# A change to a kernel

A Trainium2 kernel in Tile for eight cores. Each change is traced through the code before it is run; then its result is given, and at the end why.

## The inputs

From the reference program:

~~~python
D_MODEL = 2048
BATCH = 1
SEQ = 256
DEPTH = 1
CHUNK = 64
N_MIXERS = 2
EPS = 1e-6
GLA_HEADS = 4
GLA_KEY_WIDTH = D_MODEL // 2
GLA_VAL_WIDTH = D_MODEL
GLA_DK = GLA_KEY_WIDTH // GLA_HEADS
GLA_DV = GLA_VAL_WIDTH // GLA_HEADS
GLA_GATE_RANK = 16
GLA_GATE_TEMP = 16.0
GLA_IN_WIDTH = 2 * GLA_KEY_WIDTH + 2 * GLA_VAL_WIDTH + GLA_GATE_RANK
S5_WIDTH = D_MODEL // 2
S5_GROUP = 16
S5_GROUPS = S5_WIDTH // S5_GROUP
S5_STATE = 64
S5_DT_MIN = 1e-3
S5_DT_MAX = 1e-1
S5_EIG_CLIP = -1e-4
MLP_HIDDEN = 4 * D_MODEL
kernel_name = "hybrid_gla_s5_stream_block"
~~~

The reference program's inputs, by name, type and shape, before any split over the cores:

~~~text
x: bfloat16 [1, 256, 2048]
gla_norm: bfloat16 [1, 2048]
gla_w_in: bfloat16 [1, 2048, 6160]
gla_w_gate_up: bfloat16 [1, 16, 1024]
gla_b_gate: bfloat16 [1, 1024]
gla_o_norm: bfloat16 [1, 512]
gla_w_out: bfloat16 [1, 2048, 2048]
s5_norm: bfloat16 [0, 2048]
s5_w_in: bfloat16 [0, 2048, 1024]
s5_lam_re: bfloat16 [0, 64, 64]
s5_lam_im: bfloat16 [0, 64, 64]
s5_log_dt: bfloat16 [0, 64]
s5_b_re: bfloat16 [0, 64, 64, 16]
s5_b_im: bfloat16 [0, 64, 64, 16]
s5_c_re: bfloat16 [0, 64, 16, 64]
s5_c_im: bfloat16 [0, 64, 16, 64]
s5_d: bfloat16 [0, 1024]
s5_w_out: bfloat16 [0, 1024, 4096]
mlp_norm: bfloat16 [1, 2048]
mlp_w_up: bfloat16 [1, 2048, 8192]
mlp_w_down: bfloat16 [1, 8192, 2048]
final_norm: bfloat16 [2048]
~~~

## The kernel

This version passes the check below.

~~~python
import concourse.bass as bass
from concourse import mybir
from concourse.kernels.custom_comms.operand import DstId, remote_transfer
from concourse.replica_groups import PhysicalAddress, get_dma_mask_from_physical, logical_to_physical_core_id
BF = mybir.dt.bfloat16
F32 = mybir.dt.float32
AF = mybir.ActivationFunctionType
ALU = mybir.AluOpType
ET = mybir.EngineType
EIGHT = ("core_a", "core_b", "hbm")
HEAD = ("core_a", "core_b")
EPS = 1e-6
LN16 = 2.772588722239781
D = 2048
NP = 4
W = 256 // NP
def input_shard_spec():
    return {
        "gla_w_gate_up": (None, None, HEAD),
        "gla_b_gate": (None, HEAD),
        "gla_o_norm": (None, "hbm"),
        "gla_w_out": (None, None, EIGHT),
        "mlp_norm": (None, EIGHT),
        "mlp_w_up": (None, None, EIGHT),
        "mlp_w_down": (None, EIGHT, None),
        "final_norm": (EIGHT,),
    }
def kernel(tc, ins, outs):
    nc = tc.nc
    G = [list(range(8))]
    PE, V, A, P, SP = nc.tensor, nc.vector, nc.scalar, nc.gpsimd, nc.sync
    with tc.sbuf_pool(name="sb", bufs=1) as sb, tc.psum_pool(name="ps", bufs=8) as ps:
        def tile(shape, dt, name, bufs=None):
            if bufs is None:
                return sb.tile(shape, dt, name=name)
            return sb.tile(shape, dt, name=name, tag=name.rstrip("0123456789_"), bufs=bufs)
        def bank(name):
            return ps.tile([128, 512], F32, name=name, tag="bank")
        def behind(inst, gate):
            if gate is not None:
                tc.add_manual_dep(
                    inst.ins, gate.ins.name,
                    mybir.DependencyInfo(mybir.DependencyClass.Sync, mybir.DependencyReason.DATA), reason="gate",
                )
        every_z = [tile([128, 8, 129], F32, f"every_z{t}") for t in range(2)]
        every_h = [tile([128, 8, 129], F32, f"every_h{t}") for t in range(2)]
        recv = [[tile([128, 8, W], BF, f"recv{t}_{n}") for n in range(NP)] for t in range(2)]
        peer = [tile([128, 256], BF, f"peer{t}") for t in range(2)]
        every_f = [tile([128, 8, 132], F32, f"every_f{t}") for t in range(2)]
        flat = peer + every_z + every_h + every_f + recv[0] + recv[1]
        with tc.collective(
            replica_groups=G, shared_outs=[x[:] for x in flat], sems=10 + 2 * NP
        ) as cc, tc.manual_schedule():
            sems = list(cc.sems)
            def gather(dst, src, pattern):
                s = sems.pop()
                inc = cc.remote_dma_broadcast_einops(dst[:], src, remote_sem=s, repeat=pattern)
                cc.wait_inc(s, inc, acquire=[dst[:]])
            def scatter(dst, src, pattern):
                s = sems.pop()
                inc = cc.remote_dma_broadcast_einops(dst[:], src, remote_sem=s, rearrange=pattern)
                cc.wait_inc(s, inc, acquire=[dst[:]])
            x_sb = [tile([128, D], BF, f"big{t}", 2) for t in range(2)]
            ws = tile([128, 16, 256], BF, "ws")
            wg = tile([128, 16, 16], BF, "wg")
            wv = tile([128, 16, 256], BF, "wv")
            wr = tile([128, 16, 256], BF, "wr")
            wo = tile([128, 16, 256], BF, "wo")
            wu = tile([128, 16, 1024], BF, "wu")
            wd = tile([128, 8, 2048], BF, "wd")
            gvec = tile([16, 128], BF, "gvec")
            vecs = tile([4, 128], BF, "vecs")
            wgu = tile([17, 256], BF, "wgu")
            fin = tile([128, 256], BF, "fin")
            x = ins["x"]
            A.dma_start(out=gvec[:], in_=ins["gla_norm"][0, :].rearrange("(k p) -> k p", p=128))
            A.preload_act_table_set("natural_log_exp_and_others")
            A.dma_start(out=wgu[0:16, :], in_=ins["gla_w_gate_up"][0])
            A.dma_start(out=wgu[16:17, :], in_=ins["gla_b_gate"][:, :])
            A.dma_start(out=vecs[0:2, :], in_=ins["mlp_norm"][0, :].rearrange("(k p) -> k p", p=128))
            A.dma_start(out=vecs[2:4, :], in_=ins["gla_o_norm"][0, :].rearrange("(k p) -> k p", p=128))
            for i in range(2):
                cs = slice(1024 * i, 1024 * i + 1024)
                SP.dma_start(out=x_sb[0][:, cs], in_=x[0, 0:128, cs])
            win = ins["gla_w_in"][0].rearrange("(k p) c -> p k c", p=128)
            SP.dma_start(out=wg[:], in_=win[:, :, 6144:6160])
            SP.dma_start(out=x_sb[1][:], in_=x[0, 128:256, :])
            pid = SP.partition_id()
            soff = SP.snap((pid // 2) * 256 + ((pid % 2) * (-1024) + 1024))
            voff = SP.snap(pid * 256)
            def load_win(w, off, halves=(0, 1), gate=None):
                for i in halves:
                    ks = slice(8 * i, 8 * i + 8)
                    behind(SP.dma_start(out=w[:, ks, :], in_=win[:, ks, bass.ds(off, 256)]), gate)
            load_win(ws, soff)
            load_win(wv, voff + 2048)
            load_win(wr, voff + 4096, (0,))
            wov = ins["gla_w_out"][0].rearrange("(k p) c -> p k c", p=128)
            def load_wo(i, gate=None):
                ks = slice(8 * i, 8 * i + 8)
                behind(SP.dma_start(out=wo[:, ks, :], in_=wov[:, ks, :]), gate)
            wuv = ins["mlp_w_up"][0].rearrange("(k p) c -> p k c", p=128)
            wdv = ins["mlp_w_down"][0].rearrange("(k p) c -> p k c", p=128)
            def load_wu(c, i, gate=None):
                ks, cs = slice(8 * i, 8 * i + 8), slice(c * 256, c * 256 + 256)
                behind(SP.dma_start(out=wu[:, ks, cs], in_=wuv[:, ks, cs]), gate)
            def load_wd(m, gate=None):
                behind(SP.dma_start(out=wd[:, m, :], in_=wdv[:, m, :]), gate)
            ident = tile([128, 128], BF, "ident")
            ones = tile([128, 512], BF, "ones")
            suf = tile([128, 128], BF, "suf")
            ind = tile([128, 2], BF, "ind")
            eps = tile([128, 1], F32, "eps")
            V.memset(ones[:], 1.0)
            pv = V.partition_id()
            odd = V.snap(pv % 2)
            even = V.snap(1 - pv % 2)
            col = V.snap(pv * 256)
            even_p = P.snap(1 - P.partition_id() % 2)
            V.memset(eps[:], EPS)
            P.affine_select(out=ident[:], in_=ones[:, 0:128], pattern=[[-1, 128]], compare_op=ALU.is_equal, fill=0.0, base=0, channel_multiplier=1)
            P.affine_select(out=suf[:], in_=ones[:, 0:128], pattern=[[-1, 128]], compare_op=ALU.is_gt, fill=0.0, base=0, channel_multiplier=1)
            P.memset(suf[64:128, 0:64], 0.0)
            P.memset(ind[:], 0.0)
            P.memset(ind[0:64, 0:1], 1.0)
            P.memset(ind[64:128, 1:2], 1.0)
            table = tile([128, 2, 2], F32, "table")
            P.memset(table[:, 0, 0:1], 1.0 / 16.0)
            P.memset(table[:, 0, 1:2], 0.0)
            P.memset(table[:, 1, 0:1], 0.0)
            P.memset(table[:, 1, 1:2], -LN16)
            sel = tile([128, 1, 2], F32, "sel")
            V.tensor_copy(sel[:], table[:, bass.ds(odd, 1), :])
            nh = [0]
            def heat(n):
                nh[0] += 1
                b = bank(f"heat{nh[0]}")
                for i in range(n):
                    PE.matmul(b[:], lhsT=ones[:, 0:128], rhs=ones[:], start=True, stop=True)
            heat(4)
            def rstd(out, ms, power=-0.5, scale=1.0, name="r"):
                l = tile([128, out.shape[1]], F32, f"ln_{name}")
                A.activation(l[:], ms, AF.Ln, bias=eps[:], scale=scale)
                return A.activation(out, l[:], AF.Exp, scale=power)
            def columns(src, n, name):
                b = bank(f"{name}p")
                bb = b[:].bitcast(BF)
                PE.transpose(bb[:, 0:n], src[:], ident[0:n, 0:n])
                o = tile([128, n], F32, name)
                V.tensor_copy(o[:], bb[:, 0:n])
                return o
            gcol = columns(gvec, 16, "gcol")
            xT = [tile([128, 16, 128], BF, f"xT{t}") for t in range(2)]
            rs1, bc = [None] * 2, [None] * 2
            tbs = {}
            def turn(t, hh):
                tb = bank(f"tp{t}{hh}")
                tbv = tb[:].bitcast(BF).rearrange("p (k q) -> p k q", k=8)
                for k in range(8):
                    kk = hh * 8 + k
                    PE.transpose(tbv[:, k, :], x_sb[t][:, kk * 128 : kk * 128 + 128], ident[:])
                tbs[t, hh] = tbv
            def evac(t, a, b):
                hh, n = a // 8, b - a
                V.tensor_tensor(
                    xT[t][:, a:b, :], tbs[t, hh][:, a - 8 * hh : b - 8 * hh, :],
                    gcol[:, a:b].unsqueeze(2).to_broadcast([128, n, 128]), ALU.mult,
                )
            msx = [tile([128, 2], F32, f"msx{t}") for t in range(2)]
            def square(t, i):
                junk = tile([128, 1024], BF, f"junk{t}{i}", 1)
                A.activation(junk[:], x_sb[t][:, 1024 * i : 1024 * i + 1024], AF.Square, scale=float(D) ** -0.5, accum_out=msx[t][:, i : i + 1])
            def stat(t):
                ms = tile([128, 1], F32, f"ms{t}")
                P.tensor_tensor(ms[:], msx[t][:, 0:1], msx[t][:, 1:2], ALU.add)
                rs1[t] = tile([128, 1], F32, f"rs1_{t}")
                rstd(rs1[t][:], ms[:], name=f"x{t}")
            dh, dl = {}, {}
            def rows1(t):
                dh[t] = tile([128, 128], BF, f"dh{t}")
                dl[t] = tile([128, 128], BF, f"dl{t}")
                V.tensor_scalar(dh[t][:], ident[:], rs1[t][:], None, ALU.mult)
                V.scalar_tensor_tensor(dl[t][:], ident[:], rs1[t][:], dh[t][:], ALU.mult, ALU.subtract)
            def rows2(t):
                b = bank(f"bc{t}")
                PE.matmul(b[:, 0:128], lhsT=ones[:, 0:128], rhs=dh[t][:], start=True, stop=False)
                PE.matmul(b[:, 0:128], lhsT=ones[:, 0:128], rhs=dl[t][:], start=False, stop=True)
                bc[t] = tile([128, 128], F32, f"bc{t}")
                A.activation(bc[t][:], b[:, 0:128], AF.Copy)
            def proj(t, w, n, name, b=None, ks=range(16)):
                b = b or bank(name)
                for k in ks:
                    PE.matmul(b[:, 0:n], lhsT=xT[t][:, k, :], rhs=w[:, k, :], start=(k == 0), stop=(k == 15))
                return b
            def projT(t, w, j, ks=range(16), b=None):
                b = b or bank(f"pr{t}{j}")
                for k in ks:
                    PE.matmul(b[:, 0:128], lhsT=w[:, k, j * 128 : j * 128 + 128], rhs=xT[t][:, k, :], start=(k == 0), stop=(k == 15))
                return b[:, 0:128]
            vS, la = [None] * 2, [None] * 2
            msgk = [tile([128, 256], BF, f"msgk{t}") for t in range(2)]
            pair_cols = [tile([128, 2, 256], BF, f"pair{t}") for t in range(2)]
            qT, dec, fac = [None] * 2, [None] * 2, [None] * 2
            glTs = [tile([17, 128], BF, f"glTs{t}") for t in range(2)]
            for t in range(2):
                P.memset(glTs[t][:], 1.0)
            def gates1(t, b=None):
                b = b or proj(t, wg, 16, f"pg{t}")
                gl = tile([128, 16], BF, f"gl{t}")
                A.activation(gl[:], b[:, 0:16], AF.Copy, scale=rs1[t][:])
                return gl
            def gates2(t, gl):
                tb = bank(f"glT{t}")
                tbb = tb[:].bitcast(BF)
                PE.transpose(tbb[0:16, 0:128], gl[:], ident[:])
                glT = glTs[t]
                V.tensor_copy(glT[0:16, :], tbb[0:16, 0:128])
                return glT
            us, es = {}, {}
            def gates3a(t, glT):
                u = bank(f"u{t}")
                PE.matmul(u[:, 0:256], lhsT=glT[:], rhs=wgu[:], start=True, stop=True)
                us[t] = u
            def gates3b(t):
                u = us[t]
                e = tile([128, 256], F32, f"e{t}")
                A.activation(e[:], u[:, 0:256], AF.Abs)
                A.activation(e[:], e[:], AF.Exp, scale=-1.0)
                A.activation(e[:], e[:], AF.Ln, bias=1.0)
                es[t] = e
            def gates3c(t):
                u, e = us[t], es[t]
                la[t] = tile([128, 256], BF, f"la{t}")
                V.scalar_tensor_tensor(la[t][:], u[:, 0:256], 0.0, e[:], ALU.min, ALU.subtract)
            def gates4(t):
                s = bank(f"s{t}")
                PE.matmul(s[:, 0:256], lhsT=suf[:], rhs=la[t][:], start=True, stop=True)
                for j in range(2):
                    PE.matmul(s[:, 256 + 2 * j : 258 + 2 * j], lhsT=la[t][:, j * 128 : j * 128 + 128], rhs=ind[:], start=True, stop=True)
                fac[t] = tile([128, 256], F32, f"fac{t}")
                A.activation(fac[t][:], s[:, 0:256], AF.Exp, scale=sel[:, 0, 0:1], bias=sel[:, 0, 1:2])
                dec[t] = tile([128, 4], F32, f"dec{t}")
                A.activation(dec[t][:], s[:, 256:260], AF.Exp, scale=1.0 / 16.0)
            def send_k(t, b):
                last = V.scalar_tensor_tensor(msgk[t][:], b[:, 0:256], rs1[t][:], fac[t][:], ALU.mult, ALU.mult)
                V.tensor_copy(pair_cols[t][:, bass.ds(odd, 1), :], msgk[t][:].unsqueeze(1))
                return last
            def swap(t):
                sem = sems.pop()
                for arm in tc.SwitchCoreId([ET.Pool], n=128):
                    here = arm.pa.phys
                    there = logical_to_physical_core_id(arm.logical ^ 1, arm.node_id_4, trn_type="TRN2")
                    pa = PhysicalAddress.from_phys(there)
                    mask = get_dma_mask_from_physical(here, there)
                    engines = [e for e in range(16) if mask >> e & 1][:8]
                    cc.remote_dma_fused([
                        remote_transfer(
                            dst_ids=[DstId(rid=pa.rid, pnc=pa.pnc)], dma_engine_mask=sum(1 << e for e in engines),
                            remote_sem=sem.sem, src=msgk[t][:], dst=peer[t][:],
                        )
                    ])
                cc.wait_inc(sem, 8, acquire=[peer[t][:]])
            def fetch(t, eng=V):
                where = even if eng is V else even_p
                eng.tensor_copy(pair_cols[t][:, bass.ds(where, 1), :], peer[t][:].unsqueeze(1))
            tbq = {}
            def turn_q(t):
                tb = bank(f"qT{t}")
                tbv = tb[:].bitcast(BF)[:, 0:256].rearrange("p (j q) -> p j q", j=2)
                for j in range(2):
                    PE.transpose(tbv[:, j, :], pair_cols[t][:, 1, j * 128 : j * 128 + 128], ident[:])
                tbq[t] = tbv
            def keep_q(t):
                qT[t] = tile([128, 2, 128], BF, f"qT{t}")
                A.activation(qT[t][:], tbq[t], AF.Copy)
            def values(t, b):
                vS[t] = tile([128, 256], BF, f"v{t}")
                return A.activation(vS[t][:], b[:, 0:256], AF.Copy, scale=rs1[t][:])
            sh, se = {}, {}
            def silu1(t, bv, j):
                h = tile([128, 128], F32, f"sh{t}{j}")
                e = tile([128, 128], F32, f"se{t}{j}")
                V.tensor_tensor(h[:], bv, bc[t][:], ALU.mult)
                V.tensor_scalar(e[:], h[:], -40.0, None, ALU.max)
                sh[t, j], se[t, j] = h, e
            def sigmoid(t, js):
                for j in js:
                    A.activation(se[t, j][:], se[t, j][:], AF.Exp, scale=-1.0)
                for j in js:
                    A.activation(se[t, j][:], se[t, j][:], AF.Ln, bias=1.0)
                for j in js:
                    A.activation(se[t, j][:], se[t, j][:], AF.Exp, scale=-1.0)
            def sig(t, j, stage):
                bias, scale = ((0.0, -1.0), (1.0, 1.0), (0.0, -1.0))[stage]
                A.activation(se[t, j][:], se[t, j][:], (AF.Exp, AF.Ln, AF.Exp)[stage], bias=bias, scale=scale)
            wz = {}
            def weigh(t, j):
                wz[t, j] = tile([128, 128], F32, f"wz{t}{j}")
                V.scalar_tensor_tensor(wz[t, j][:], sh[t, j][:], vcol[:, 2 + j : 3 + j], oTs[t][:, j, :], ALU.mult, ALU.mult)
            states = {}
            msgz, o2, oTs = [None] * 2, [None] * 2, [None] * 2
            pbs = {}
            def outer(t):
                for c in range(2):
                    rws = slice(64 * c, 64 * c + 64)
                    pb = bank(f"pb{t}{c}")
                    for j in range(2):
                        PE.matmul(pb[:, j * 256 : j * 256 + 256], lhsT=pair_cols[t][rws, 0, j * 128 : j * 128 + 128], rhs=vS[t][rws, :], start=True, stop=True)
                    pbs[t, c] = pb
            def accumulate(t, c, js=(0, 1)):
                pb = pbs[t, c]
                if (t, c) == (0, 0):
                    S = tile([128, 2, 256], BF, f"S{t}{c}")
                    A.activation(S[:], pb[:].rearrange("p (j v) -> p j v", j=2), AF.Copy)
                    states[t, c] = S
                    return
                if 0 in js:
                    states[t, c] = tile([128, 2, 256], BF, f"S{t}{c}")
                before = states[(t, c - 1) if c else (t - 1, 1)]
                for j in js:
                    V.scalar_tensor_tensor(
                        states[t, c][:, j, :], before[:, j, :], dec[t][:, 2 * j + c : 2 * j + c + 1],
                        pb[:, j * 256 : j * 256 + 256], ALU.mult, ALU.add,
                    )
            oQs = {}
            P11 = tile([128, 2, 256], BF, "P11")
            qd = tile([128, 2, 64], BF, "qd")
            def tail_terms():
                A.activation(P11[:], pbs[1, 1][:].rearrange("p (j v) -> p j v", j=2), AF.Copy)
                for j in range(2):
                    V.tensor_scalar(qd[:, j, :], qT[1][:, j, 64:128], dec[1][:, 2 * j + 1 : 2 * j + 2], None, ALU.mult)
            def gla_tail():
                for dst in (oTs[1], oQs[1]):
                    for jj in range(2):
                        terms = [(P11, j, qT[1][:, j, 64:128]) for j in range(2)] + [(states[1, 0], j, qd[:, j, :]) for j in range(2)]
                        for i, (S, j, q) in enumerate(terms):
                            PE.matmul(
                                dst[:, jj, 64:128], lhsT=S[:, j, jj * 128 : jj * 128 + 128], rhs=q,
                                start=(i == 0), stop=(i == 3),
                            )
            def gla(t, c):
                if c == 0:
                    oTs[t] = bank(f"oT{t}")[:, 0:256].rearrange("p (j q) -> p j q", j=2)
                    oQs[t] = bank(f"oQ{t}")[:, 0:256].rearrange("p (j q) -> p j q", j=2)
                rws = slice(64 * c, 64 * c + 64)
                for dst in (oTs[t], oQs[t]):
                    for jj in range(2):
                        for j in range(2):
                            PE.matmul(
                                dst[:, jj, rws], lhsT=states[t, c][:, j, jj * 128 : jj * 128 + 128], rhs=qT[t][:, j, rws],
                                start=(j == 0), stop=(j == 1),
                            )
            def moment1(t):
                msgz[t] = tile([128, 129], F32, f"msgz{t}")
                o2[t] = tile([128, 2, 128], BF, f"o2{t}")
                A.activation(o2[t][:], oQs[t], AF.Square)
            def moment2(t):
                sp = bank(f"sp{t}")
                for j in range(2):
                    PE.matmul(sp[:, 0:1], lhsT=o2[t][:, j, :], rhs=ones[:, 0:1], start=(j == 0), stop=(j == 1))
                return A.activation(msgz[t][:, 128:129], sp[:, 0:1], AF.Copy)
            def blend(t, j):
                return V.tensor_tensor(msgz[t][:, j * 64 : j * 64 + 64].bitcast(BF), wz[t, j][:], se[t, j][:], ALU.mult)
            def send_z(t):
                gather(every_z[t], msgz[t][:], "R p f -> S p R f")
            h1 = [None] * 2
            hb = [None] * 2
            msgh = [None] * 2
            late = {}
            rhs_ = {}
            def wout1(t):
                szv = every_z[t][:, :, 128:129].rearrange("p (h two) o -> p h (two o)", two=2)
                ssh = tile([128, 4], F32, f"ssh{t}")
                V.tensor_tensor(ssh[:], szv[:, :, 0], szv[:, :, 1], ALU.add)
                rh = tile([128, 4], F32, f"rh{t}")
                rstd(rh[:], ssh[:], scale=1.0 / 512.0, name=f"z{t}")
                rhs_[t] = rh
            def wout2(t):
                ez = every_z[t][:].bitcast(BF)
                rh = rhs_[t]
                acc = tile([128, 256], F32, f"h1_{t}")
                hb[t] = tile([128, 256], BF, f"hb{t}")
                msgh[t] = tile([128, 129], F32, f"msgh{t}")
                for h in range(4):
                    b = bank(f"wo{t}{h}")
                    for k in range(4):
                        r, j = 2 * h + k // 2, k % 2
                        PE.matmul(
                            b[:, 0:256], lhsT=ez[:, r, j * 128 : j * 128 + 128], rhs=wo[:, r * 2 + j, :],
                            start=(k == 0), stop=(k == 3),
                        )
                    for a, n in ((0, 128), (128, 128)):
                        cs = slice(a, a + n)
                        V.scalar_tensor_tensor(
                            hb[t][:, cs] if h == 3 else acc[:, cs], b[:, cs], rh[:, h : h + 1],
                            x_sb[t][:, bass.ds(col + a, n)] if h == 0 else acc[:, cs], ALU.mult, ALU.add,
                        )
                    if h == 3:
                        h1[t] = tile([128, 256], F32, f"h1f_{t}")
                        late[t] = lambda b=b, h=h: V.scalar_tensor_tensor(h1[t][:], b[:, 0:256], rh[:, h : h + 1], acc[:], ALU.mult, ALU.add)
            def send_h(t):
                for j in range(2):
                    tb = bank(f"hT{t}{j}")
                    tbv = tb[:].bitcast(BF)[:, 0:128]
                    PE.transpose(tbv, hb[t][:, j * 128 : j * 128 + 128], ident[:])
                    last = V.tensor_scalar(msgh[t][:, 64 * j : 64 * j + 64].bitcast(BF), tbv, vcol[:, j : j + 1], None, ALU.mult)
                j1 = tile([128, 256], BF, f"jj{t}", 1)
                A.activation(j1[:], hb[t][:], AF.Square, scale=float(D) ** -0.5, accum_out=msgh[t][:, 128:129])
                gather(every_h[t], msgh[t][:], "R p f -> S p R f")
                return last
            aT = tile([128, 8, 256], BF, "aT")
            rsq = [None] * 2
            def up_scale(t):
                ss = tile([128, 1], F32, f"ss2_{t}")
                V.reduce_sum(ss[:], every_h[t][:, :, 128], axis=mybir.AxisListType.X)
                r = tile([128, 1], F32, f"rsq{t}")
                rstd(r[:], ss[:], power=-1.0, name=f"h{t}")
                rsq[t] = r
            def up_mm(t, m, mid=None):
                eh = every_h[t][:].bitcast(BF)
                b = bank(f"up{t}{m}")
                for k in range(16):
                    if k == 8 and mid:
                        mid()
                    PE.matmul(
                        b[:, 0:128], lhsT=wu[:, k, m * 128 : m * 128 + 128],
                        rhs=eh[:, k // 2, (k % 2) * 128 : (k % 2) * 128 + 128], start=(k == 0), stop=(k == 15),
                    )
                return b
            def up_ev(t, m, b):
                rl = tile([128, 128], F32, f"rl{t}{m}", 4)
                A.activation(rl[:], b[:, 0:128], AF.Relu)
                V.tensor_tensor(aT[:, m, t * 128 : t * 128 + 128], b[:, 0:128], rl[:], ALU.mult)
            def up(t, ms, mid=None):
                for m in ms:
                    up_ev(t, m, up_mm(t, m, mid))
            wdv4 = wd[:].rearrange("p m (s n c) -> p m s n c", s=8, n=NP)
            def down_mm(t, b, n, m):
                PE.matmul(
                    b[:].rearrange("p (s c) -> p s c", s=8), lhsT=aT[:, m, t * 128 : t * 128 + 128],
                    rhs=wdv4[:, m, :, n, :], start=(m == 0), stop=(m == 7),
                )
            def down_send(t, b, n):
                y = tile([128, 8 * W], BF, f"y{t}{n}", 5)
                A.activation(y[:, 0 : 4 * W], b[:, 0 : 4 * W], AF.Copy, scale=rsq[t][:])
                V.tensor_scalar(y[:, 4 * W :], b[:, 4 * W :], rsq[t][:], None, ALU.mult)
                scatter(recv[t][n], y[:], "R p (S c) -> S p R c")
            def down_split(t, n):
                bb = [bank(f"dn{t}{n}{i}") for i in range(2)]
                for m in range(8):
                    for i in range(2):
                        PE.matmul(
                            bb[i][:, 0 : 4 * W].rearrange("p (s c) -> p s c", s=4), lhsT=aT[:, m, t * 128 : t * 128 + 128],
                            rhs=wdv4[:, m, 4 * i : 4 * i + 4, n, :], start=(m == 0), stop=(m == 7),
                        )
                return bb
            def split_send(t, bb, n):
                y = tile([128, 8 * W], BF, f"y{t}{n}", 5)
                A.activation(y[:, 0 : 4 * W], bb[0][:, 0 : 4 * W], AF.Copy, scale=rsq[t][:])
                V.tensor_scalar(y[:, 4 * W :], bb[1][:, 0 : 4 * W], rsq[t][:], None, ALU.mult)
                scatter(recv[t][n], y[:], "R p (S c) -> S p R c")
            msgfa = [tile([128, 96], F32, f"msgfa{t}") for t in range(2)]
            msgfb = [tile([128, 36], F32, f"msgfb{t}") for t in range(2)]
            h2 = [tile([128, 256], F32, f"h2_{t}") for t in range(2)]
            def piece(t, n, s):
                cs = slice(n * W, n * W + W)
                V.tensor_tensor(h2[t][:, cs], s, h1[t][:, cs], ALU.add)
                j2 = tile([128, W], BF, f"jk{t}{n}", 2)
                A.activation(j2[:], h2[t][:, cs], AF.Square, scale=float(D) ** -0.5, accum_out=msgfb[t][:, 32 + n : 33 + n])
                dst = msgfa[t][:, 32 * n : 32 * n + 32] if n < 3 else msgfb[t][:, 0:32]
                done = V.tensor_tensor(dst.bitcast(BF), h2[t][:, cs], fin[:, cs], ALU.mult)
                if n == 2:
                    gather(every_f[t][:, :, 0:96], msgfa[t][:], "R p f -> S p R f")
                if n == 3:
                    gather(every_f[t][:, :, 96:132], msgfb[t][:], "R p f -> S p R f")
                return done
            def sum_pe(t, n):
                b = bank(f"fs{t}{n}")
                for r in range(8):
                    PE.matmul(b[:, 0:W], lhsT=ident[:], rhs=recv[t][n][:, r, :], start=(r == 0), stop=(r == 7))
                return piece(t, n, b[:, 0:W])
            def sum_v(t, n):
                s = tile([128, W], F32, f"rs{t}{n}", 2)
                V.reduce_sum(s[:], recv[t][n][:].rearrange("p r c -> p c r"), axis=mybir.AxisListType.X)
                piece(t, n, s[:])
            finals = {}
            def last1(t):
                tot = tile([128, 1], F32, f"tot{t}")
                V.reduce_sum(tot[:], every_f[t][:, :, 128:132], axis=mybir.AxisListType.XY)
                r = tile([128, 1], F32, f"rs3_{t}")
                rstd(r[:], tot[:], name=f"f{t}")
                o = tile([128, D], BF, f"big{2 + t}", 2)[:].rearrange("p (r f) -> p r f", r=8)
                ef = every_f[t][:].bitcast(BF)
                finals[t] = (r, o, ef)
            def scale(t, a, b, eng):
                r, o, ef = finals[t]
                if eng is V:
                    V.tensor_scalar(o[:, a:b, :], ef[:, a:b, 0:256], r[:], None, ALU.mult)
                else:
                    A.activation(o[:, a:b, :], ef[:, a:b, 0:256], AF.Copy, scale=r[:])
            def store(t, a, b, gate=None):
                behind(SP.dma_start(
                    out=outs[0][0, t * 128 : t * 128 + 128, 256 * a : 256 * b].rearrange("p (r f) -> p r f", r=b - a),
                    in_=finals[t][1][:, a:b, :],
                ), gate)
            square(0, 0)
            turn(0, 0)
            evac(0, 0, 8)
            square(0, 1)
            turn(0, 1)
            stat(0)
            evac(0, 8, 16)
            pg0 = proj(0, wg, 16, "pg0", None, range(8))
            heat(3)
            gl0 = gates1(0, proj(0, wg, 16, "pg0", pg0, range(8, 16)))
            glT0 = gates2(0, gl0)
            turn(1, 0)
            gates3a(0, glT0)
            vcol = columns(vecs, 4, "vcol")
            gates3b(0)
            evac(1, 0, 8)
            b0 = proj(0, ws, 256, "ps0", None, range(13))
            gates3c(0)
            gates4(0)
            proj(0, ws, 256, "ps0", b0, range(13, 16))
            turn(1, 1)
            k0 = send_k(0, b0)
            load_win(wr, voff + 4096, (1,), k0)
            load_wo(0)
            load_wo(1)
            swap(0)
            evac(1, 8, 12)
            v0 = proj(0, wv, 256, "pv0", None, range(8))
            square(1, 0)
            rows1(0)
            evac(1, 12, 16)
            square(1, 1)
            stat(1)
            b1 = proj(1, ws, 256, "ps1", None, range(2))
            proj(0, wv, 256, "pv0", v0, range(8, 16))
            values(0, v0)
            gl1 = gates1(1)
            rows2(0)
            fetch(0)
            turn_q(0)
            outer(0)
            accumulate(0, 0)
            keep_q(0)
            r00 = bank("pr00")
            r01 = bank("pr01")
            lo, hi = range(8), range(8, 16)
            projT(0, wr, 0, lo, r00)
            projT(0, wr, 1, lo, r01)
            accumulate(0, 1)
            glT1 = gates2(1, gl1)
            projT(0, wr, 0, hi, r00)
            silu1(0, r00[:, 0:128], 0)
            projT(0, wr, 1, hi, r01)
            silu1(0, r01[:, 0:128], 1)
            gates3a(1, glT1)
            gla(0, 0)
            gla(0, 1)
            sig(0, 0, 0)
            sig(0, 0, 1)
            sig(0, 1, 0)
            moment1(0)
            sig(0, 0, 2)
            sig(0, 1, 1)
            weigh(0, 0)
            weigh(0, 1)
            proj(1, ws, 256, "ps1", b1, range(2, 6))
            moment2(0)
            sig(0, 1, 2)
            blend(0, 0)
            z0 = blend(0, 1)
            gates3b(1)
            send_z(0)
            gates3c(1)
            proj(1, ws, 256, "ps1", b1, range(6, 16))
            v1 = proj(1, wv, 256, "pv1", None, range(6))
            gates4(1)
            rows1(1)
            proj(1, wv, 256, "pv1", v1, range(6, 11))
            wout1(0)
            k1 = send_k(1, b1)
            swap(1)
            load_wu(0, 0)
            load_wu(0, 1, z0)
            load_wu(1, 0, k1)
            wout2(0)
            fetch(1, P)
            proj(1, wv, 256, "pv1", v1, range(11, 16))
            values(1, v1)
            turn_q(1)
            hh0 = send_h(0)
            load_wu(1, 1, hh0)
            load_wu(2, 0, hh0)
            keep_q(1)
            r10 = bank("pr10")
            projT(1, wr, 0, lo, r10)
            outer(1)
            accumulate(1, 0)
            tail_terms()
            projT(1, wr, 0, hi, r10)
            rows2(1)
            silu1(1, r10[:, 0:128], 0)
            r11 = projT(1, wr, 1)
            gla(1, 0)
            silu1(1, r11, 1)
            sig(1, 0, 0)
            sig(1, 0, 1)
            gla_tail()
            sig(1, 1, 0)
            sig(1, 0, 2)
            moment1(1)
            sig(1, 1, 1)
            sig(1, 1, 2)
            weigh(1, 0)
            weigh(1, 1)
            blend(1, 0)
            z1 = blend(1, 1)
            up(0, (0,), lambda: moment2(1))
            send_z(1)
            late[0]()
            load_wu(2, 1, z1)
            load_wu(3, 0)
            load_wu(3, 1)
            up_scale(0)
            up(0, (1,))
            b = up_mm(0, 2)
            wout1(1)
            wout2(1)
            up_ev(0, 2, b)
            b = up_mm(0, 3)
            hh1 = send_h(1)
            up_ev(0, 3, b)
            late[1]()
            behind(SP.dma_start(out=fin[:], in_=ins["final_norm"][:].partition_broadcast(128)), hh1)
            for m in range(8):
                load_wd(m)
            up(0, (4, 5, 6))
            up_scale(1)
            up(0, (7,))
            up(1, range(8))
            bs = [bank(f"dn0{n}") for n in range(NP)]
            for m in range(8):
                for n in range(NP):
                    down_mm(0, bs[n], n, m)
            for n in range(NP):
                down_send(0, bs[n], n)
            bb = down_split(1, 0)
            sum_v(0, 0)
            sum_v(0, 1)
            split_send(1, bb, 0)
            bb = down_split(1, 1)
            sum_v(0, 2)
            sum_v(0, 3)
            split_send(1, bb, 1)
            bb = down_split(1, 2)
            sum_pe(1, 0)
            split_send(1, bb, 2)
            bb = down_split(1, 3)
            split_send(1, bb, 3)
            last1(0)
            sum_pe(1, 1)
            sum_pe(1, 2)
            scale(0, 0, 4, V)
            gate = sum_pe(1, 3)
            scale(0, 4, 8, V)
            store(0, 0, 4, gate)
            store(0, 4, 8, gate)
            last1(1)
            for a, b in ((0, 2), (2, 4), (4, 8)):
                scale(1, a, b, V)
                store(1, a, b)
~~~

## The check

Each version is built for the chip and then run in the instruction-level simulator with its race detector on. The run must end, and the outputs must be finite and agree with the reference within bounds. A version can fail by a data race, a semaphore race, a deadlock, NaN or inf, wrong values, a read of memory that it has not written, or a refusal by the build. The simulator fills memory that was never written with NaN and refuses most reads of bytes that still belong to an earlier tile. Tile gives a tile its slot at its first write; tiles of one tag take their slots in the order in which the code first writes them, while other ready work may be reordered; a deadlock over slots is found when the kernel is built.

## Change 1, to the kernel above

~~~diff
--- before.py
+++ after.py
@@ -353,7 +353,7 @@
             def moment1(t):
                 msgz[t] = tile([128, 129], F32, f"msgz{t}")
                 o2[t] = tile([128, 2, 128], BF, f"o2{t}")
-                A.activation(o2[t][:], oQs[t], AF.Square)
+                A.activation(o2[t][:], oQs[t], AF.Square, scale=512.0 ** -0.5)
             def moment2(t):
                 sp = bank(f"sp{t}")
                 for j in range(2):
@@ -373,7 +373,7 @@
                 ssh = tile([128, 4], F32, f"ssh{t}")
                 V.tensor_tensor(ssh[:], szv[:, :, 0], szv[:, :, 1], ALU.add)
                 rh = tile([128, 4], F32, f"rh{t}")
-                rstd(rh[:], ssh[:], scale=1.0 / 512.0, name=f"z{t}")
+                P.tensor_scalar(rh[:], ssh[:], EPS, -0.5, ALU.add, ALU.pow)
                 rhs_[t] = rh
             def wout2(t):
                 ez = every_z[t][:].bitcast(BF)
@@ -488,7 +488,7 @@
                 tot = tile([128, 1], F32, f"tot{t}")
                 V.reduce_sum(tot[:], every_f[t][:, :, 128:132], axis=mybir.AxisListType.XY)
                 r = tile([128, 1], F32, f"rs3_{t}")
-                rstd(r[:], tot[:], name=f"f{t}")
+                P.tensor_scalar(r[:], tot[:], EPS, -0.5, ALU.add, ALU.pow)
                 o = tile([128, D], BF, f"big{2 + t}", 2)[:].rearrange("p (r f) -> p r f", r=8)
                 ef = every_f[t][:].bitcast(BF)
                 finals[t] = (r, o, ef)
@@ -657,8 +657,8 @@
             sum_v(0, 3)
             split_send(1, bb, 1)
             bb = down_split(1, 2)
-            sum_pe(1, 0)
             split_send(1, bb, 2)
+            sum_v(1, 0)
             bb = down_split(1, 3)
             split_send(1, bb, 3)
             last1(0)
~~~

### Trace

1. The diff, hunk by hunk.
   - `moment1`: the Square activation gains `scale=512.0 ** -0.5`. It reads `oQs[t]` (PSUM) and writes `o2[t]` (BF16).
   - `wout1`: `rstd(rh, ssh, scale=1/512)` becomes `P.tensor_scalar(rh, ssh, EPS, -0.5, add, pow)`, on [128,4] F32 in SBUF.
   - `last1`: `rstd(r, tot)` becomes the same Pool form on [128,1] F32.
   - Schedule: `sum_pe(1, 0)` before `split_send(1, bb, 2)` becomes `sum_v(1, 0)` after it. This drops bank `fs10` and adds `rs10` (tag from `rs10`) and a VectorE reduce of `recv[1][0]`.

2. Hunk 1, arithmetic. ACTIVATE computes func(scale*in + bias), so Square gives o²/512. `moment2` sums it with `ones[:, 0:1]` over both j into `msgz[t][:, 128:129]`. `wout1` adds the two cores' sums and formerly used exp(-0.5·ln(ss/512 + EPS)). Now it is (ss' + EPS)^-0.5 with ss' = ss/512. These are equal. `msgz` column 128 has no other reader: `szv` is its only view. BF16 has fp32-like exponent range, so a factor of 512 costs no relative precision. Closed by `szv = every_z[t][:, :, 128:129]`.

3. Hunk 2, operands. Is the Pool instruction legal? `ssh` and `rh` are SBUF tiles from `sb.tile`, so the ban on GpSimd touching PSUM does not bite. EPS and -0.5 are immediates; EPS is defined at module level as 1e-6, distinct from the tile `eps`. ALU.add then ALU.pow is two-op `tensor_scalar`. Whether Pool carries `pow` is a point on which the Trainium skill does not say; no printed line refuses it. The base is a sum of squares plus 1e-6, so positive, and no NaN arises.

4. Hunk 2, ordering. `ssh` is written by V, read by P; `rh` written by P, read by V in `wout2` as `rh[:, h : h + 1]`. Both are tracked tiles, so Tile places the semaphores. Names `ssh{t}`, `rh{t}` are unique, each with its own space. Does Pool queue order create a cycle? `wout1(0)` precedes `swap(1)` and `fetch(1, P)`. Under program order Pool waits for `every_z[0]`, which needs each core's `send_z(0)`, issued earlier. `swap(1)` is then delayed until all cores' z0 arrive. z0 depends on `swap(0)`, not on `swap(1)`. No cycle.
   `wout1(1)` sits after `send_z(1)`; `send_h(1)` follows it. The gather for t=1 needs only z1 from every core, already issued. No cycle.

5. Hunk 3. `tot` sums columns 128:132 of `every_f[t]`, four piece sums over eight cores, each scaled by D^-0.5 inside Square. (tot + EPS)^-0.5 matches the old formula. `last1(0)` on Pool waits for `every_f[0]`, whose gathers `piece(0, 2)` and `piece(0, 3)` are issued before. If later Pool sends queue behind it, could they be needed by it? `every_f[0]` depends on the `recv[0]` scatters, all issued by `down_send(0, ...)` earlier, and on no Pool send issued after `last1(0)`. No cycle. `scale(0, ...)` reads r on V after P; a tracked edge.

6. Hunk 4, dependence. `sum_v(1, 0)` reads `recv[1][0]`, acquired by `scatter` in `split_send(1, bb, 0)`, which is earlier. Moving it after `split_send(1, bb, 2)` makes the V part of that send no longer wait on the arrival. `sum_v` writes `s` [128, 64] F32, then `piece(1, 0, s)` uses `h1[1]`, written by `late[1]()`, and `fin`.
   - Tag: `name.rstrip("0123456789_")` turns `rs10` into `rs`, bufs=2. Earlier `rs00`..`rs03` cycle the slots; `rs10` takes the slot of `rs02`, whose reader is `piece(0, 2)`, already issued. `rs1_0` and `rs3_0` pass no `bufs`, so they get no shared tag. `rs10` does not clash with the name `rs1_0`.
   - `piece(1, 0)` writes `msgfa[1]` columns 0:32 and `msgfb[1]` column 32, before n=2 and n=3 send. `jk10` uses tag `jk` as before.

7. Hunk 4, precision and banks. The reduce is over r of BF16 input into F32 output; `sum_v(0, n)` has the same dtypes and shapes, and F32 output meets low-precision accumulation. PSUM: `bank` tag has 8 slots; dropping `fs10` only removes a claimant. `dn12{0,1}` are read in `split_send`, then `dn13{0,1}` follow, with releases by readers already issued in order. `sum_pe(1, 1)` onward is unaffected.

8. Did a removed rstd carry anything needed? `eps` is still used by `stat` and `up_scale`, and the table set still serves Exp and Ln. The `ln_z`, `ln_f` tiles disappear, which shrinks space.

9. Weighing. The arithmetic is equivalent, orderings are tracked and no remote dependency cycle forms. The riskiest new access is Pool's `pow` write of `rh`, closed for legality of memory by `rh = tile([128, 4], F32, ...)`; only its acceptance as an operation remains uncertain. Forecast: it passes, with a build refusal the leading alternative.

Verdict before the run: it passes the check (chance of passing: 83 in 100).

### Result

The version was refused by the build.

~~~text
AssertionError: tensor_scalar on nc.gpsimd: op0=add and op1=pow must each be one of bypass, add, subtract, mult, max, min, is_equal, is_gt, is_ge, is_le, is_lt, the Pool engine's TENSOR_SCALAR op set (neuron-cc: NCC_IXCG966 "Instruction engine check failed (Pool)"; a bit-vector op pair is a Vector-engine-only form there, NCC_IBIR766). not_equal and the bit-vector ops run on nc.vector.tensor_scalar; divide, pow, mod and abs_max on neither engine's tensor_scalar
~~~

## Why change 1 failed

Another version passed the same check. Against the failing version:

~~~diff
--- before.py
+++ after.py
@@ -353,7 +353,7 @@
             def moment1(t):
                 msgz[t] = tile([128, 129], F32, f"msgz{t}")
                 o2[t] = tile([128, 2, 128], BF, f"o2{t}")
-                A.activation(o2[t][:], oQs[t], AF.Square, scale=512.0 ** -0.5)
+                A.activation(o2[t][:], oQs[t], AF.Square)
             def moment2(t):
                 sp = bank(f"sp{t}")
                 for j in range(2):
@@ -373,7 +373,7 @@
                 ssh = tile([128, 4], F32, f"ssh{t}")
                 V.tensor_tensor(ssh[:], szv[:, :, 0], szv[:, :, 1], ALU.add)
                 rh = tile([128, 4], F32, f"rh{t}")
-                P.tensor_scalar(rh[:], ssh[:], EPS, -0.5, ALU.add, ALU.pow)
+                rstd(rh[:], ssh[:], scale=1.0 / 512.0, name=f"z{t}")
                 rhs_[t] = rh
             def wout2(t):
                 ez = every_z[t][:].bitcast(BF)
@@ -445,9 +445,11 @@
                 A.activation(y[:, 0 : 4 * W], b[:, 0 : 4 * W], AF.Copy, scale=rsq[t][:])
                 V.tensor_scalar(y[:, 4 * W :], b[:, 4 * W :], rsq[t][:], None, ALU.mult)
                 scatter(recv[t][n], y[:], "R p (S c) -> S p R c")
-            def down_split(t, n):
+            def down_split(t, n, mid=None):
                 bb = [bank(f"dn{t}{n}{i}") for i in range(2)]
                 for m in range(8):
+                    if m == 6 and mid:
+                        mid()
                     for i in range(2):
                         PE.matmul(
                             bb[i][:, 0 : 4 * W].rearrange("p (s c) -> p s c", s=4), lhsT=aT[:, m, t * 128 : t * 128 + 128],
@@ -488,7 +490,7 @@
                 tot = tile([128, 1], F32, f"tot{t}")
                 V.reduce_sum(tot[:], every_f[t][:, :, 128:132], axis=mybir.AxisListType.XY)
                 r = tile([128, 1], F32, f"rs3_{t}")
-                P.tensor_scalar(r[:], tot[:], EPS, -0.5, ALU.add, ALU.pow)
+                rstd(r[:], tot[:], name=f"f{t}")
                 o = tile([128, D], BF, f"big{2 + t}", 2)[:].rearrange("p (r f) -> p r f", r=8)
                 ef = every_f[t][:].bitcast(BF)
                 finals[t] = (r, o, ef)
@@ -661,9 +663,9 @@
             sum_v(1, 0)
             bb = down_split(1, 3)
             split_send(1, bb, 3)
-            last1(0)
             sum_pe(1, 1)
             sum_pe(1, 2)
+            last1(0)
             scale(0, 0, 4, V)
             gate = sum_pe(1, 3)
             scale(0, 4, 8, V)
~~~

The message rejects a `tensor_scalar` on `nc.gpsimd` with `op0=add` and `op1=pow`. Two lines of change 1 have that form: `P.tensor_scalar(rh[:], ssh[:], EPS, -0.5, ALU.add, ALU.pow)` in `wout1` and `P.tensor_scalar(r[:], tot[:], EPS, -0.5, ALU.add, ALU.pow)` in `last1`. `P` is `nc.gpsimd`.

The rule comes from the message: each op must be in the Pool engine's TENSOR_SCALAR set, which it lists as bypass, add, subtract, mult, max, min and five comparisons (`not_equal` is not among them). `add` is in it; `pow` is not. Building runs the schedule in order, so `wout1(0)` is likely the call that raised the assertion; the message does not name the line. `last1` would meet the same rule (not run separately).

The passing version replaces both lines with `rstd(...)`, the Ln and Exp activations on ScalarE. In `wout1` it restores `scale=1.0 / 512.0`, and `moment1` loses its factor in step. That cures the fault, since no Pool `pow` remains. Moving the instruction to `nc.vector` would not, because the message says `pow` runs on neither engine's `tensor_scalar`.

On a chip. The build refuses this version, so no program exists and nothing reaches a chip.

The trace in hindsight. Step 3 went wrong. It asked whether Pool carries `pow`, wrote "the Trainium skill does not say; no printed line refuses it", and went on as if that were permission. The last step kept it as the leading alternative, yet called the Pool write "closed for legality of memory", which is a different question from the op.

The printed code gave a warning: every inverse root in the passing kernel goes through `rstd` as `AF.Ln` then `AF.Exp`, and no `tensor_scalar` there uses `pow`; Pool's other arithmetic is `tensor_tensor` with `ALU.add`. That was a reason for doubt, not proof. The exact op set appears in the message, and it is a fixed rule of the builder.

The arithmetic of steps 2 and 5 stands. The remaining steps concern a program that was never built; the passing version keeps the `sum_v(1, 0)` placement that steps 6 and 7 examined.

To carry over. When a change moves a computation to a Pool `tensor_scalar`, check each ALU op against that instruction's own op set before tracing anything else; `pow` is outside it, on Pool and on Vector alike.
